# A change to a kernel

A Trainium2 kernel in raw Bass. Each change is traced through the code before it is run; then its result is given, and at the end why.

## The inputs

From the reference program:

~~~python
D_MODEL = 2048
BATCH = 1
SEQ = 512
DEPTH = 1
DEC_BATCH = 1
DEC_SEQ = 256
PAST_LEN = 128
ATTN_HEADS = 16
ATTN_HEAD_DIM = 128
ATTN_WIDTH = ATTN_HEADS * ATTN_HEAD_DIM
DILATED_PATTERNS = ((128, 1), (512, 4), (2048, 16))
N_BUCKETS = 32
BUCKET_MAX_DIST = 1024
SSM_HEADS = 32
SSM_HEAD_DIM = 64
SSM_WIDTH = SSM_HEADS * SSM_HEAD_DIM
SSM_GROUPS = 4
SSM_HEADS_PER_GROUP = SSM_HEADS // SSM_GROUPS
SSM_STATE = 128
CONV_WIDTH = 5
CHUNK = 128
CONV_CH = SSM_WIDTH + 2 * SSM_GROUPS * SSM_STATE
MIX_WIDTH = ATTN_WIDTH + SSM_WIDTH
IN_COLS = 4 * ATTN_WIDTH + SSM_WIDTH + CONV_CH + 2 * SSM_HEADS
EPS = 1e-6
kernel_name = "hybrid_dilated_attn_ssd_encoder"
_drawn_inputs = setup_inputs
def setup_inputs(seed: int = 0) -> dict:
    key = jax.random.key(seed)
    ks = jax.random.split(key, 16)
    f32 = jnp.float32
    dt0 = jnp.exp(jax.random.uniform(ks[8], (DEPTH, SSM_HEADS), f32) * (math.log(0.1) - math.log(0.001))
                  + math.log(0.001))
    dt1 = jnp.exp(jax.random.uniform(ks[9], (DEPTH, SSM_HEADS), f32) * (math.log(0.1) - math.log(0.001))
                  + math.log(0.001))
    return {
        "x_prompt": jax.random.normal(ks[0], (BATCH, SEQ, D_MODEL), f32),
        "x_sample": jax.random.normal(ks[1], (DEC_BATCH, DEC_SEQ, D_MODEL), f32),
        "pre_norm_g": 1.0 + 0.1 * jax.random.normal(ks[2], (DEPTH, D_MODEL), f32),
        "w_in": jax.random.normal(ks[3], (DEPTH, D_MODEL, IN_COLS), f32) * D_MODEL ** -0.5,
        "rel_bias_table": 0.5 * jax.random.normal(ks[4], (N_BUCKETS, ATTN_HEADS), f32),
        "attn_norm_g": 1.0 + 0.1 * jax.random.normal(ks[5], (DEPTH, ATTN_WIDTH), f32),
        "conv_w": jax.random.normal(ks[6], (DEPTH, CONV_WIDTH, CONV_CH), f32) * CONV_WIDTH ** -0.5,
        "conv_b": 0.02 * jax.random.normal(ks[7], (DEPTH, CONV_CH), f32),
        "dt_bias_fwd": dt0 + jnp.log(-jnp.expm1(-dt0)),
        "dt_bias_bwd": dt1 + jnp.log(-jnp.expm1(-dt1)),
        "a_log_fwd": jnp.log(jax.random.uniform(ks[10], (DEPTH, SSM_HEADS), f32, 1.0, 16.0)),
        "a_log_bwd": jnp.log(jax.random.uniform(ks[11], (DEPTH, SSM_HEADS), f32, 1.0, 16.0)),
        "d_skip": 1.0 + 0.1 * jax.random.normal(ks[12], (DEPTH, SSM_HEADS), f32),
        "ssm_norm_g": 1.0 + 0.1 * jax.random.normal(ks[13], (DEPTH, SSM_WIDTH), f32),
        "w_out": jax.random.normal(ks[14], (DEPTH, MIX_WIDTH, D_MODEL), f32) * MIX_WIDTH ** -0.5,
        "post_norm_g": 1.0 + 0.1 * jax.random.normal(ks[15], (DEPTH, D_MODEL), f32),
    }
def setup_inputs(seed=0):
    import zlib
    import numpy as np
    out = dict(_drawn_inputs(seed))
    spreads = {}
    factors = {'conv_b': 2.956}
    for name, (base, spread) in spreads.items():
        noise = np.random.default_rng([zlib.crc32(name.encode()), seed]).standard_normal(out[name].shape)
        drawn = base * np.exp(spread * noise) if base else spread * noise
        out[name] = __import__('jax').numpy.asarray(drawn.astype(out[name].dtype))
    for name, factor in factors.items():
        out[name] = (out[name] * factor).astype(out[name].dtype)
    return out
~~~

## The kernel

This version passes the check below. Parts that the changes do not touch are left out, as marked.

~~~python
import math
from contextlib import ExitStack
import numpy as np
import concourse.bass as bass
from concourse import mybir
P = 128
D_MODEL = 2048
SEQ, DEC_SEQ = 512, 256
T = SEQ + DEC_SEQ
HEADS, HEAD_DIM = 16, 128
WINDOWS = ((128, 1), (512, 4), (2048, 16))
N_BUCKETS, BUCKET_MAX_DIST = 32, 1024
SSM_HEADS, SSM_GROUPS = 32, 4
CONV_W = 5
# ... lines 15 to 17 left out
TT = T // P
PCH = SEQ // P
HALF_T = T // 2
KC = 4
NCH = KT // KC
SSM_TILES = 16
COL_Q, COL_K, COL_V, COL_ZA, COL_ZS, COL_XS, COL_B, COL_C, COL_DT = (
    0, 2048, 4096, 6144, 8192, 10240, 12288, 12800, 13312)
LOOP_COLS = (COL_V, COL_Q, COL_K, COL_ZA, COL_XS, COL_ZS)
V, Q, K, ZA, XS, ZS = range(6)
TILES = len(LOOP_COLS)
PRO_TILES = 2 * SSM_GROUPS + 1
PRO_CHUNKS = PRO_TILES * NCH
IT_CHUNKS = TILES * NCH
STRIP = SEQ + 3 * P
BROW = 1024
RUNS = []
# ... lines 35 to 40 left out
PAIRS = sum(r[3] for r in RUNS)
GRP = 4
STEPS = 32 // GRP
STEP_GROUPS = (4, 5, 6, 7, 0, 1, 2, 3)
NB = 4
NBW = D_MODEL // NB
UNITS = STEPS * NB
DVE_PER_PASS = 28
def t5_bucket(rel):
    nb = N_BUCKETS // 2
# ... lines 51 to 65 left out
def encoder(nc, x_prompt, x_sample, pre_g, w_in, rel_table, attn_g, conv_w, conv_b, dtb_f, dtb_b,
# ... lines 67 to 70 left out
    ds = bass.ds
    ctx = ExitStack()
    with ctx:
        def sb(name, shape, dt=f32):
            return ctx.enter_context(nc.sbuf_tensor(name, shape, dt))
        def sem(name):
            return ctx.enter_context(nc.semaphore(name))
        h_hi = sb("h_hi", [P, KT * T], f32r)
        h_lo = sb("h_lo", [P, KT * T], f32r)
        w_raw = sb("w_raw", [P, NCH, KC * P])
# ... lines 81 to 83 left out
        ident, tri_f, tri_b, stri_f, stri_b, ones = (sq_c[:, i * P:(i + 1) * P] for i in range(6))
        tri_incl, tri_strict = (tri_f, tri_b), (stri_f, stri_b)
        conv_cols = sb("conv_cols", [P, CONV_W * 24])
        vec_cols = sb("vec_cols", [P, 72])
        convb_cols, pre_cols, mix_cols = vec_cols[:, 0:24], vec_cols[:, 24:40], vec_cols[:, 40:72]
        skip_cols = sb("skip_cols", [P, SSM_TILES])
        loc_dt = sb("loc_dt", [P, 2 * TT * 64])
        loc_cols, dt_cols = loc_dt[:, 0:TT * 64], loc_dt[:, TT * 64:]
        coef = sb("coef", [P, PAIRS * 32])
        osq_sum = sb("osq_sum", [P, T])
        cur = sb("cur", [P, 128])
        tap_cur, bias_cur, skip_cur = cur[:, 0:5], cur[:, 5:6], cur[:, 6:7]
        coef_cur, loc_cur, dt_cur = cur[:, 8:36], cur[:, 36:60], cur[:, 60:84]
# ... lines 97 to 104 left out
        XW = T + 8
        xs_raw = carve(XW)
        qT, kT, vT, v_tok, za, xsT, zs = (carve(T) for _ in range(7))
        strip = carve(STRIP)
# ... lines 109 to 114 left out
        decay = carve(4 * T)
        er = carve(2 * T)
        cb = carve(PAIRS * P + 2 * T)
        x_tok = carve(T)
        conv = sqT
# ... lines 120 to 140 left out
        MG = GRP * T
        m_hi = [h_hi[:, i * MG:(i + 1) * MG] for i in range(2)]
        m_lo = [h_lo[:, i * MG:(i + 1) * MG] for i in range(2)]
        WG = GRP * NBW
        w2_hi = [h_hi[:, 2 * MG + i * WG:2 * MG + (i + 1) * WG] for i in range(2)]
        w2_lo = [h_lo[:, 2 * MG + i * WG:2 * MG + (i + 1) * WG] for i in range(2)]
        acc = stage[:, 0:TT * D_MODEL]
# ... lines 148 to 153 stand in the diff
        r_cur = sb("r_cur", [P, 2, TT])
        fin = sb("fin", [P, 3, TT])
        ps = ctx.enter_context(nc.psum_tensor("ps", [P, 8, 512], f32))
        x_in = [sem(f"x_in{t}") for t in range(TT)]
        small_in, hot_in, brow_out, strip_out = sem("small_in"), sem("hot_in"), sem("brow_out"), sem("strip_out")
        row_in = sem("row_in")
        x_squared, x_ms, x_root, x_rinv, x_scaled = (sem(n) for n in (
            "x_squared", "x_ms", "x_root", "x_rinv", "x_scaled"))
        cols_ready, cols_read, brow_ready, brow_read = (sem(n) for n in (
            "cols_ready", "cols_read", "brow_ready", "brow_read"))
        table_ones = sem("table_ones")
        xt_done, h_hi_done, h_lo_done = sem("xt_done"), sem("h_hi_done"), sem("h_lo_done")
        w_in_s = [sem(f"w_in{c}") for c in range(NCH)]
        w_hi_done, w_lo_done, w_used = sem("w_hi_done"), sem("w_lo_done"), sem("w_used")
        tile_done, tile_out = sem("tile_done"), sem("tile_out")
        pads = sem("pads")
        bc_conved, bc_silu, pcb_ready, pcb_read, cb_stored = (sem(n) for n in (
            "bc_conved", "bc_silu", "pcb_ready", "pcb_read", "cb_stored"))
        dt_out, dtt_ready, dt_exp_arg, dt_exp, a_exp, adt_ready = (sem(n) for n in (
            "dt_out", "dtt_ready", "dt_exp_arg", "dt_exp", "a_exp", "adt_ready"))
        cum_ready, loc_read, rows_read, coef_exp, coef_done = (sem(n) for n in (
            "cum_ready", "loc_read", "rows_read", "coef_exp", "coef_done"))
        rows_stored = sem("rows_stored")
        strip_in, decay_in, er_in, cb_in = sem("strip_in"), sem("decay_in"), sem("er_in"), sem("cb_in")
        scores_ready, sscores_ready, pt_ready, pts_ready, pv_ready, vt_ready = (sem(n) for n in (
            "scores_ready", "sscores_ready", "pt_ready", "pts_ready", "pv_ready", "vt_ready"))
        biased, negmax, probs_exp, normed, pt_out_act, pt_out_dve, pts_out = (sem(n) for n in (
            "biased", "negmax", "probs_exp", "normed", "pt_out_act", "pt_out_dve", "pts_out"))
        o_out, o_sq, att_gated, ua_stored, vt_out = (sem(n) for n in (
            "o_out", "o_sq", "att_gated", "ua_stored", "vt_out"))
        conved, xs_silu, xt_ready, xt_out, xsc_done, decay_arg, decay_exp, wmat_done = (sem(n) for n in (
            "conved", "xs_silu", "xt_ready", "xt_out", "xsc_done", "decay_arg", "decay_exp", "wmat_done"))
# ... lines 186 to 193 stand in the diff
            "ssum_ready", "stat_ready", "stat_read", "r_root", "r_ready", "part_ready", "acc_added"))
        xb_in = [sem(f"xb_in{i}") for i in range(3)]
        fin_sq, fin_ms, fin_root, fin_done, y_out = (sem(n) for n in (
            "fin_sq", "fin_ms", "fin_root", "fin_done", "y_out"))
        w_rows = w_in[0].rearrange("(k p) n -> p k n", p=P)
        w2_rows = w_out[0].rearrange("(k p) n -> p k n", p=P)
        chunk_of = lambda i, m: PRO_CHUNKS + IT_CHUNKS * i + m
# ... lines 201 to 203 left out
        def _(sp):
# ... lines 205 to 211 left out
            for t in range(TT):
                src = x_prompt[0, t * P:(t + 1) * P, :] if t < PCH else x_sample[0, (t - PCH) * P:(t - PCH + 1) * P, :]
                sp.dma_start(x_rows[t], src).then_inc(x_in[t], 16)
            sp.dma_start(table[0:32, :], rel_table).then_inc(hot_in, 16)
            sp.dma_start(hot, hots).then_inc(hot_in, 16)
            def load_w(n, col, c, width=P, waited=False):
                src = w_rows[:, c * KC:(c + 1) * KC, ds(col, width)]
# ... lines 219 to 254 left out
            def load_strip(i):
                if not isinstance(i, int):
                    sp.wait_ge(biased, 6 * i)
                sp.dma_start(strip, strip_scr[ds(i * P, P), :]).then_inc(strip_in, 16)
            def iteration(i, a):
                for m in range(IT_CHUNKS):
                    j, c = divmod(m, NCH)
                    if m == NCH and a is not None:
                        sp.wait_ge(w_lo_done, chunk_of(i, m) - NCH + 1)
# ... lines 264 to 274 left out
            for m in range(16, IT_CHUNKS):
                j, c = divmod(m, NCH)
                load_w(chunk_of(0, m), LOOP_COLS[j], c)
            sp.wait_ge(rows_stored, 32)
            sp.wait_ge(cb_stored, 16 * SSM_GROUPS)
            with sp.Fori(0, HEADS - 1) as a:
# ... lines 281 to 290 stand in the diff
                sp.dma_start(u_raw.rearrange("p (k t) -> p k t", k=GRP),
                             u_scr[g0 * P:(g0 + GRP) * P, :].rearrange("(k p) t -> p k t", p=P)).then_inc(u_in, 16)
            def load_w2(u):
                if u >= 2:
                    sp.wait_ge(w2_lo_done, u - 1)
                s, nb = divmod(u, NB)
# ... lines 297 to 307 stand in the diff
            def x_src(t):
                return x_prompt[0, t * P:(t + 1) * P, :] if t < PCH else x_sample[0, (t - PCH) * P:(t - PCH + 1) * P, :]
            for t in range(3):
                sp.dma_start(x_back[t], x_src(t)).then_inc(xb_in[t], 16)
            for t in range(TT):
                sp.wait_ge(fin_done, t + 1)
                dst = y_prompt[0, t * P:(t + 1) * P, :] if t < PCH else y_sample[0, (t - PCH) * P:(t - PCH + 1) * P, :]
                sp.dma_start(dst, acc[:, t * D_MODEL:(t + 1) * D_MODEL]).then_inc(y_out, 16)
# ... lines 316 to 319 left out
        def _(pe):
# ... lines 321 to 419 left out
            def slot(s, a, i):
# ... lines 421 to 499 left out
                if a is not None and s == 11:
                    pe.wait_ge(y_gated, a + 1)
                if i is not None and s == 10:
                    pe.wait_ge(tile_out, tile_of(i, V) + 1)
# ... lines 504 to 508 left out
                    for half, bank in ((0, 7), (1, 4)):
# ... lines 510 to 513 left out
                        last.then_inc(vt_ready, 1)
# ... lines 515 to 519 left out
                        dt_transposes()
                    if a is None and s == 4:
                        dt_cumulate()
                    slot(s, a, i)
# ... lines 524 to 552 stand in the diff
                act.wait_ge(x_in[t], 16)
                if t:
                    act.wait_ge(x_squared, t)
                nc.scalar.activation(x_junk, x_rows[t], ACT.Square, accum_out=ssq[:, t:t + 1]).then_inc(x_squared, 1)
# ... lines 557 to 562 left out
            def split_hi(n, c, tile):
# ... lines 564 to 569 left out
                nc.scalar.activation(w_hi[:, c, :], w_raw[:, c, :], ACT.Copy).then_inc(w_hi_done, 1)
            def tile_ready(tile):
                act.wait_ge(tile_done, tile + 1)
            def tile_into(tile, parity, dst, func=ACT.Copy, scale=1.0):
                nc.scalar.activation(dst.rearrange("p (b t) -> p b t", b=2),
                                     ps[:, 2 * parity:2 * parity + 2, 0:HALF_T], func, scale=scale
                                     ).then_inc(tile_out, 1)
# ... lines 577 to 581 left out
            def silu(dst, src, done):
                nc.scalar.activation(dst[:, 0:SEQ], src[:, 0:SEQ], ACT.Silu)
                nc.scalar.activation(dst[:, SEQ:T], src[:, SEQ + 4:T + 4], ACT.Silu).then_inc(done, 1)
            act.wait_ge(cols_read, 2)
            for k in range(KT):
                act.wait_ge(xt_done, k + 1)
                nc.scalar.activation(h_hi[:, k * T:(k + 1) * T].rearrange("p (b t) -> p b t", b=2),
                                     ps[:, 2 * (k % 4):2 * (k % 4) + 2, 0:HALF_T], ACT.Copy,
                                     scale=pre_cols[:, k:k + 1]).then_inc(h_hi_done, 1)
# ... lines 591 to 612 left out
            def store_cb(g):
                act.wait_ge(pcb_read, 5 * g + 5)
                act.dma_start(cb_scr[ds(g * P, P), :], cb).then_inc(cb_stored, 16)
# ... lines 616 to 621 left out
            for s in range(2):
                for m in (2 * s + 4, 2 * s + 5):
                    split_hi(dt_n + m, m % NCH, PRO_TILES - 1 + m // NCH)
                if s == 1:
# ... lines 626 to 628 left out
                    silu(bcT[1], bc_conv[1], bc_silu)
                    tile_ready(PRO_TILES - 1)
                    for b in range(2):
                        out = nc.scalar.activation(dtT[:, b * HALF_T:(b + 1) * HALF_T], ps[0:64, b, 0:HALF_T], ACT.Copy)
                        if b:
                            out.then_inc(dt_out, 1)
# ... lines 635 to 640 stand in the diff
                    for t in range(PCH):
                        nc.scalar.activation(probs[:, t * SEQ:(t + 1) * SEQ], probs[:, t * SEQ:(t + 1) * SEQ], ACT.Exp,
                                             bias=nmx[:, t:t + 1], accum_out=lsum[:, t:t + 1]).then_inc(probs_exp, 1)
                if i is None and s == 0:
# ... lines 645 to 648 left out
                if a is not None and s == 1:
                    act.wait_ge(negmax, 2 * a + 2)
                    for t in range(2):
                        nc.scalar.activation(probs_s[:, t * DEC_SEQ:(t + 1) * DEC_SEQ],
                                             probs_s[:, t * DEC_SEQ:(t + 1) * DEC_SEQ], ACT.Exp,
                                             bias=nmx[:, PCH + t:PCH + t + 1],
                                             accum_out=lsum[:, PCH + t:PCH + t + 1]).then_inc(probs_exp, 1)
# ... lines 656 to 660 left out
                if i is not None and s == 3:
                    tile_ready(tile_of(i, Q))
                    if a is not None:
                        act.wait_ge(sscores_ready, a + 1)
                    tile_into(tile_of(i, Q), 0, qT, scale=HEAD_DIM ** -0.5)
# ... lines 666 to 673 stand in the diff
                    act.wait_ge(pv_ready, 2 * a + 2)
                    nc.scalar.activation(oT[:, SEQ:T], ps[:, 6, 0:DEC_SEQ], ACT.Copy).then_inc(o_out, 1)
                    act.wait_ge(o_out, 2 * a + 2)
                    act.wait_ge(xs_silu, a + 1)
                    nc.scalar.activation(sqT[:, 0:T], oT, ACT.Square).then_inc(o_sq, 1)
                if i is not None and s == 5:
                    tile_ready(tile_of(i, K))
                    tile_into(tile_of(i, K), 1, kT)
                if a is not None and s == 5:
                    for half, bank in ((0, 7), (1, 4)):
                        act.wait_ge(xt_ready, 2 * a + half + 1)
                        nc.scalar.activation(x_tok[:, half * HALF_T:(half + 1) * HALF_T], ps[:, bank, 0:HALF_T],
# ... lines 686 to 694 stand in the diff
                if a is not None and s == 8:
                    act.wait_ge(ua_stored, 16 * a + 16)
                if i is not None and s == 9:
                    tile_ready(tile_of(i, XS))
# ... lines 699 to 701 left out
                if i is not None and s == 10:
                    for half, bank in ((0, 7), (1, 4)):
                        act.wait_ge(vt_ready, 2 * i + half + 1)
                        nc.scalar.activation(v_tok[:, half * HALF_T:(half + 1) * HALF_T], ps[:, bank, 0:HALF_T],
                                             ACT.Copy).then_inc(vt_out, 1)
                if a is not None and s == 10:
                    act.wait_ge(y_gated, a + 1)
                    act.dma_start(u_scr[ds((a + HEADS) * P, P), :], y).then_inc(ys_stored, 16)
# ... lines 710 to 712 left out
            def dt_step(s):
                if s == 0:
                    act.wait_ge(row_in, 64)
                    nc.scalar.activation(a_row, a_row, ACT.Exp).then_inc(a_exp, 1)
                    act.wait_ge(dt_exp_arg, 1)
                    nc.scalar.activation(du, du, ACT.Exp).then_inc(dt_exp, 1)
                if s == 4:
                    act.wait_ge(cum_ready, 2)
                    nc.scalar.activation(loc_rows[:, 0:SEQ], ps[0:64, 5, :], ACT.Copy).then_inc(rows_read, 1)
                    nc.scalar.activation(loc_rows[:, SEQ:T], ps[0:64, 6, 0:DEC_SEQ], ACT.Copy).then_inc(rows_read, 1)
                    act.wait_ge(rows_read, 2)
                    nc.scalar.activation(er_rows, loc_rows, ACT.Exp).then_inc(rows_read, 1)
# ... lines 725 to 728 left out
                    nc.scalar.activation(coef[:, :], ps[:, 7, 0:PAIRS * 32], ACT.Exp).then_inc(coef_exp, 1)
            def iteration(i, a, final=False):
                for s in range(2 * TILES):
                    for m in (2 * s + 4, 2 * s + 5):
                        if not (final and m >= IT_CHUNKS):
                            split_hi(chunk_of(i, m), m % NCH, tile_of(i, m // NCH))
# ... lines 735 to 766 stand in the diff
                for nb in range(NB):
                    u = s * NB + nb
                    if u + 1 < UNITS:
                        w2_split(u + 1)
# ... lines 771 to 777 stand in the diff
                                     accum_out=fin[:, 0, t:t + 1]).then_inc(fin_sq, 1)
                act.wait_ge(fin_ms, t + 1)
                nc.scalar.activation(fin[:, 2, t:t + 1], fin[:, 1, t:t + 1], ACT.Sqrt).then_inc(fin_root, 1)
        @block.vector
        def _(dve):
            seq = [0, 0]
            def did(ins):
                ins.then_inc(dve_seq, 1)
                seq[1] += 1
            def settle():
                dve.wait_ge(dve_seq, seq[0] + seq[1])
            def copy(dst, src):
                return nc.vector.tensor_copy(dst, src)
# ... lines 791 to 793 left out
            copy(conv_cols[:, :], ps[:, 0, 0:120]).then_inc(cols_read, 1)
            copy(vec_cols[:, :], ps[:, 0, 128:200]).then_inc(cols_read, 1)
            for n in range(2):
                dve.wait_ge(brow_ready, n + 1)
                copy(brow[:, n * 512:(n + 1) * 512], ps[0:16, 1 + n, :]).then_inc(brow_read, 1)
            dve.wait_ge(x_squared, TT)
            nc.vector.tensor_scalar(ssq, ssq, 1.0 / D_MODEL, EPS, ALU.mult, ALU.add).then_inc(x_ms, 1)
# ... lines 801 to 824 left out
            def convolve(dst, src, tap, bias, done):
                W = T + 4
                did(nc.vector.tensor_scalar(dst[:, 0:W], src[:, 0:W], tap(0), bias, ALU.mult, ALU.add))
                for k in range(1, CONV_W):
                    settle()
                    ins = nc.vector.scalar_tensor_tensor(dst[:, 0:W], src[:, k:k + W], tap(k), dst[:, 0:W],
                                                         ALU.mult, ALU.add)
                    if k < CONV_W - 1:
                        did(ins)
                    else:
                        ins.then_inc(done, 1)
            def bc_conv_step(g):
                taps = conv_cols[:, :].rearrange("p (k t) -> p k t", k=CONV_W)
# ... lines 838 to 846 left out
            def cb_out(g, sample):
                own = cb[:, PAIRS * P:].rearrange("p (d c n) -> p d c n", d=2, c=TT)
# ... lines 849 to 891 left out
            def tt(out, a, b, op):
                did(nc.vector.tensor_tensor(out, a, b, op))
            def dt_step(s):
                if s == 0:
# ... lines 896 to 922 left out
                    nc.vector.scalar_tensor_tensor(
                        per_chunk(adt), per_chunk(dt_cols[:, :]), -1.0,
                        a_row.unsqueeze(1).broadcast_to([P, TT, 64]), ALU.mult, ALU.mult).then_inc(adt_ready, 1)
                if s == 4:
                    dve.wait_ge(cum_ready, 1)
                    copy(loc_cols[:, :], ps[:, 4, 0:W6]).then_inc(loc_read, 1)
                    dve.wait_ge(coef_exp, 1)
                    coef3 = coef[:, :].rearrange("p (r h) -> p r h", h=32)
                    dt3 = dt_cols[:, :].rearrange("p (c n) -> p c n", c=TT)
                    for d, lc, sc0, n, pair0 in RUNS:
                        tt(coef3[:, pair0:pair0 + n, :], coef3[:, pair0:pair0 + n, :],
# ... lines 934 to 955 stand in the diff
                            out=probs[:, t * SEQ:(t + 1) * SEQ], in0=ps[:, 4 + t, :], in1=strip[:, o:o + SEQ],
                            scale=1.0, scalar=-3e38, op0=ALU.add, op1=ALU.max,
                            accum_out=mx[:, t:t + 1]).then_inc(biased, 1)
                    dve.wait_ge(biased, 6 * a + 4)
                    nc.vector.tensor_scalar(nmx[:, 0:4], mx[:, 0:4], -1.0, None, ALU.mult).then_inc(negmax, 1)
                if s == 1:
                    dve.wait_ge(sscores_ready, a + 1)
                    dve.wait_ge(probs_exp, 6 * a + 4)
                    did(nc.vector.reciprocal(rinv[:, 0:4], lsum[:, 0:4]))
                    for t in range(2):
                        o = SEQ - P - t * P
                        nc.vector.tensor_tensor_reduce(
                            out=probs_s[:, t * DEC_SEQ:(t + 1) * DEC_SEQ],
                            in0=ps[:, 4, t * DEC_SEQ:(t + 1) * DEC_SEQ], in1=strip[:, o:o + DEC_SEQ],
                            scale=1.0, scalar=-3e38, op0=ALU.add, op1=ALU.max,
                            accum_out=mx[:, 4 + t:5 + t]).then_inc(biased, 1)
                    dve.wait_ge(biased, 6 * a + 6)
                    nc.vector.tensor_scalar(nmx[:, 4:6], mx[:, 4:6], -1.0, None, ALU.mult).then_inc(negmax, 1)
                    settle()
                    for t in range(PCH):
                        nc.vector.tensor_scalar(probs[:, t * SEQ:(t + 1) * SEQ], probs[:, t * SEQ:(t + 1) * SEQ],
                                                rinv[:, t:t + 1], None, ALU.mult).then_inc(normed, 1)
                if s == 2:
                    dve.wait_ge(probs_exp, 6 * a + 6)
                    did(nc.vector.reciprocal(rinv[:, 4:6], lsum[:, 4:6]))
                    settle()
                    for t in range(2):
                        nc.vector.tensor_scalar(probs_s[:, t * DEC_SEQ:(t + 1) * DEC_SEQ],
                                                probs_s[:, t * DEC_SEQ:(t + 1) * DEC_SEQ],
                                                rinv[:, 4 + t:5 + t], None, ALU.mult).then_inc(normed, 1)
# ... lines 986 to 993 stand in the diff
                    settle()
                    nc.vector.tensor_tensor(oT, oT, za, ALU.mult).then_inc(att_gated, 1)
                if s == 5:
                    dve.wait_ge(xt_out, 2 * a + 2)
                    dve.wait_ge(pv_ready, 2 * a + 1)
                    cc = coef_cur.rearrange("p (r h) -> p r h", h=2)
                    for n_run, (d, lc, sc0, n, pair0) in enumerate(RUNS):
                        ins = nc.vector.tensor_tensor(
                            xsc[:, pair0 * P:(pair0 + n) * P].rearrange("p (r n) -> p r n", n=64),
                            x_tok[:, sc0 * P:(sc0 + n) * P].rearrange("p (r n) -> p r n", n=64),
# ... lines 1004 to 1027 stand in the diff
                    dve.wait_ge(er_in, 32 * a + 32)
                    for d, bp, bs, p0, p1, q0 in ((0, 5, 6, P, SEQ, P), (1, 7, 4, 0, SEQ - P, 0)):
                        dve.wait_ge(off_ready, 2 * a + d + 1)
                        tt(ytmp[:, p0:p1], ps[:, bp, p0:p1], er[:, d * T + p0:d * T + p1], ALU.mult)
                        nc.vector.tensor_tensor(ytmp[:, SEQ + q0:SEQ + q0 + P], ps[:, bs, q0:q0 + P],
                                                er[:, d * T + SEQ + q0:d * T + SEQ + q0 + P], ALU.mult
# ... lines 1034 to 1040 left out
                if s == 9:
# ... lines 1042 to 1046 left out
                    dve.wait_ge(tile_out, PRO_TILES + TILES * a + ZS + 1)
                    nc.vector.tensor_tensor(y, y, zs, ALU.mult).then_inc(y_gated, 1)
                if s == 11:
                    dve.wait_ge(ys_stored, 16 * a + 16)
            def iteration(i, a, final=False):
                for s in range(2 * TILES):
                    for m in (2 * s + 4, 2 * s + 5):
                        if not (final and m >= IT_CHUNKS):
                            split_lo(chunk_of(i, m), m % NCH)
# ... lines 1056 to 1061 stand in the diff
                seq[:] = [start + DVE_PER_PASS * a, 0]
                iteration(a + 1, a)
# ... lines 1064 to 1085 stand in the diff
                        copy(ssum, osq_sum[:, :]).then_inc(ssum_ready, 1)
                dve.wait_ge(m_hi_done, GRP * s + k + 1)
                kt = STEP_GROUPS[s] * GRP + k
# ... lines 1089 to 1097 stand in the diff
                                        1.0 / (GRP * P if s < 4 else D_MODEL), EPS, ALU.mult, ALU.add
                                        ).then_inc(stat_read, 1)
                dve.wait_ge(r_root, s + 1)
                nc.vector.reciprocal(r_cur[:, s % 2, :], r_cur[:, s % 2, :]).then_inc(r_ready, 1)
                dve.wait_ge(r_ready, s + 1)
                for nb in range(NB):
                    u = s * NB + nb
                    if u + 1 < UNITS:
                        w2_split(u + 1)
                    if s + 1 < STEPS:
# ... lines 1108 to 1115 stand in the diff
            for t in range(TT):
                row = acc[:, t * D_MODEL:(t + 1) * D_MODEL]
                dve.wait_ge(fin_sq, t + 1)
                nc.vector.tensor_scalar(fin[:, 1, t:t + 1], fin[:, 0, t:t + 1], 1.0 / D_MODEL, EPS, ALU.mult, ALU.add
                                        ).then_inc(fin_ms, 1)
                did(nc.vector.tensor_tensor(row, row, g_row, ALU.mult))
# ... lines 1122 to 1149 left out
~~~

## The check

Each version is built for the chip and then run in the instruction-level simulator with its race detector on. The run must end, and the outputs must be finite and agree with the reference within bounds. A version can fail by a data race, a semaphore race, a deadlock, NaN or inf, wrong values, a read of memory that it has not written, or a refusal by the build. The simulator fills memory that was never written with NaN and refuses most reads of bytes that still belong to an earlier tile.

## Change 1, to the kernel above

~~~diff
--- before.py
+++ after.py
@@ -148,6 +148,9 @@
         w2_raw = [stage[:, TT * D_MODEL + i * WG:TT * D_MODEL + (i + 1) * WG] for i in range(2)]
         u_raw = stage[:, TT * D_MODEL + 2 * WG:TT * D_MODEL + 2 * WG + MG]
         usq = stage[:, TT * D_MODEL + 2 * WG + MG:TT * D_MODEL + 2 * WG + 2 * MG]
+        w2_first = w_raw[:, :, :].rearrange("p a b -> p (a b)")
+        u_first = [vT, qT, kT, strip[:, 0:T]]
+        usq_first = xs_raw[:, 0:T]
         ssum = loc_dt[:, :]
         g_row = w_raw[:, :, :].rearrange("p a b -> p (a b)")
         x_back = [stage[:, TT * D_MODEL + i * D_MODEL:TT * D_MODEL + (i + 1) * D_MODEL] for i in range(3)]
@@ -186,8 +189,10 @@
         off_ready, off_read, diag_ready, y_gated, ys_stored = (sem(n) for n in (
             "off_ready", "off_read", "diag_ready", "y_gated", "ys_stored"))
         dve_seq = sem("dve_seq")
+        u_first_in = [sem(f"u_first_in{k}") for k in range(GRP)]
         u_in, w2_in = sem("u_in"), [sem(f"w2_in{i}") for i in range(2)]
         g_in = sem("g_in")
+        usq_added = sem("usq_added")
         usq_done, m_hi_done, m_lo_done, w2_hi_done, w2_lo_done = (sem(n) for n in (
             "usq_done", "m_hi_done", "m_lo_done", "w2_hi_done", "w2_lo_done"))
         ssum_ready, stat_ready, stat_read, r_root, r_ready, part_ready, acc_added = (sem(n) for n in (
@@ -281,10 +286,26 @@
                 iteration(a + 1, a)
             sp.wait_ge(y_gated, HEADS - 1)
             reload(HEADS - 1)
+            sp.wait_ge(w_lo_done, PRO_CHUNKS + IT_CHUNKS * HEADS)
+            sp.dma_start(w2_first.rearrange("p (k n) -> p k n", k=GRP),
+                         w2_rows[:, STEP_GROUPS[0] * GRP:(STEP_GROUPS[0] + 1) * GRP, 0:NBW]).then_inc(w2_in[0], 16)
+            sp.wait_ge(ys_stored, 16 * (SSM_TILES - 1))
+            for k in range(GRP):
+                if k == 0:
+                    sp.wait_ge(vt_ready, 2 * HEADS)
+                if k == 1:
+                    sp.wait_ge(scores_ready, PCH * HEADS)
+                    sp.wait_ge(sscores_ready, HEADS)
+                if k == 3:
+                    sp.wait_ge(biased, 6 * HEADS)
+                row = (STEP_GROUPS[0] * GRP + k) * P
+                sp.dma_start(u_first[k], u_scr[row:row + P, :]).then_inc(u_first_in[k], 16)
             sp.wait_ge(ua_stored, 16 * HEADS)
             sp.wait_ge(ys_stored, 16 * SSM_TILES)
+            sp.wait_ge(m_lo_done, GRP)
+            sp.wait_ge(w2_lo_done, 1)
             def load_u(s):
-                if s:
+                if s > 1:
                     sp.wait_ge(m_lo_done, GRP * s)
                     sp.wait_ge(ssum_ready, s)
                 g0 = STEP_GROUPS[s] * GRP
@@ -297,11 +318,12 @@
                 k0 = STEP_GROUPS[s] * GRP
                 sp.dma_start(w2_raw[u % 2].rearrange("p (k n) -> p k n", k=GRP),
                              w2_rows[:, k0:k0 + GRP, nb * NBW:(nb + 1) * NBW]).then_inc(w2_in[u % 2], 16)
-            load_u(0)
+            load_w2(1)
+            load_u(1)
             sp.dma_start(g_row, post_g.partition_broadcast(P).rearrange("p a b -> p (a b)")).then_inc(g_in, 16)
-            for u in range(UNITS):
+            for u in range(2, UNITS):
                 load_w2(u)
-                if u % NB == 2 and u // NB + 1 < STEPS:
+                if u > NB and u % NB == 2 and u // NB + 1 < STEPS:
                     load_u(u // NB + 1)
             sp.wait_ge(w2_lo_done, UNITS)
             sp.wait_ge(m_lo_done, GRP * STEPS)
@@ -524,29 +546,53 @@
             iteration(0, None)
             with pe.Fori(0, HEADS - 1) as a:
                 iteration(a + 1, a)
+            def part(step, par, unit, nb, t, waits=()):
+                for k in range(GRP):
+                    for p, (m, w) in enumerate(((m_hi, w2_hi), (m_hi, w2_lo), (m_lo, w2_hi))):
+                        last = nc.tensor.matmul(
+                            ps[:, t, :], m[par][:, k * T + t * P:k * T + (t + 1) * P],
+                            w[nb % 2][:, k * NBW:(k + 1) * NBW],
+                            start=(k == 0 and p == 0), stop=(k == GRP - 1 and p == 2))
+                last.then_inc(part_ready, 1)
+            def sums_of_squares(step):
+                pe.wait_ge(ssum_ready, step + 1)
+                for t in range(TT):
+                    last = nc.tensor.matmul(ps[:, 6, t:t + 1], ssum[:, t * P:(t + 1) * P], ones[:, 0:1],
+                                            start=True, stop=True)
+                last.then_inc(stat_ready, 1)
+            def out_unit(step, par, unit, nb):
+                pe.wait_ge(w2_lo_done, unit + 1)
+                for t in range(TT):
+                    pe.wait_ge(acc_added, (unit - 1) * TT + (t + 1))
+                    part(step, par, unit, nb, t)
+            def out_pair(pair):
+                for par in range(2):
+                    step = pair * 2 + par
+                    if not (isinstance(step, int) and step == 0):
+                        sums_of_squares(step)
+                        pe.wait_ge(m_lo_done, GRP * step + GRP)
+                    for nb in range(NB):
+                        unit = pair * (2 * NB) + (par * NB + nb)
+                        if not (isinstance(unit, int) and unit == 0):
+                            out_unit(step, par, unit, nb)
             for s in range(2 * TILES):
                 slot(s, HEADS - 1, None)
-            with pe.Fori(0, STEPS // 2) as pair:
-                for par in range(2):
-                    step = pair * 2 + par
-                    pe.wait_ge(ssum_ready, step + 1)
-                    for t in range(TT):
-                        last = nc.tensor.matmul(ps[:, 6, t:t + 1], ssum[:, t * P:(t + 1) * P], ones[:, 0:1],
-                                                start=True, stop=True)
-                    last.then_inc(stat_ready, 1)
-                    pe.wait_ge(m_lo_done, GRP * step + GRP)
-                    for nb in range(NB):
-                        unit = pair * (2 * NB) + (par * NB + nb)
-                        pe.wait_ge(w2_lo_done, unit + 1)
-                        for t in range(TT):
-                            pe.wait_ge(acc_added, unit * TT + (t + 1))
-                            for k in range(GRP):
-                                for p, (m, w) in enumerate(((m_hi, w2_hi), (m_hi, w2_lo), (m_lo, w2_hi))):
-                                    last = nc.tensor.matmul(
-                                        ps[:, t, :], m[par][:, k * T + t * P:k * T + (t + 1) * P],
-                                        w[nb % 2][:, k * NBW:(k + 1) * NBW],
-                                        start=(k == 0 and p == 0), stop=(k == GRP - 1 and p == 2))
-                            last.then_inc(part_ready, 1)
+                if s == 5:
+                    pe.wait_ge(tile_out, PRO_TILES + TILES * HEADS)
+                    pe.wait_ge(m_lo_done, GRP)
+                    pe.wait_ge(w2_lo_done, 1)
+                    part(0, 0, 0, 0, 0)
+                    part(0, 0, 0, 0, 1)
+                if s == 7:
+                    part(0, 0, 0, 0, 2)
+                if s == 9:
+                    part(0, 0, 0, 0, 3)
+            sums_of_squares(0)
+            part(0, 0, 0, 0, 4)
+            part(0, 0, 0, 0, 5)
+            out_pair(0)
+            with pe.Fori(1, STEPS // 2) as pair:
+                out_pair(pair)
         @block.scalar
         def _(act):
             for t in range(TT):
@@ -635,6 +681,12 @@
             act.wait_ge(dt_out, 1)
             nc.scalar.activation(cur[0:1, 120:121], cur[0:1, 114:115], ACT.Copy).then_inc(tile_out, 1)
             store_cb(last)
+            def silu_of_xs(a):
+                act.wait_ge(conved, a + 1)
+                silu(xsT, conv, xs_silu)
+            def exp_of_decays(a):
+                act.wait_ge(decay_arg, a + 1)
+                nc.scalar.activation(decay, decay, ACT.Exp).then_inc(decay_exp, 1)
             def step(s, a, i):
                 if a is not None and s == 0:
                     act.wait_ge(negmax, 2 * a + 1)
@@ -666,8 +718,8 @@
                 if a is not None and s == 3:
                     act.wait_ge(pts_ready, a + 1)
                     nc.scalar.activation(pT_s, ps[:, 4, :], ACT.Copy).then_inc(pts_out, 1)
-                    act.wait_ge(conved, a + 1)
-                    silu(xsT, conv, xs_silu)
+                    if i is not None:
+                        silu_of_xs(a)
                 if a is not None and s == 4:
                     act.wait_ge(pv_ready, 2 * a + 1)
                     nc.scalar.activation(oT[:, 0:SEQ], ps[:, 5, :], ACT.Copy).then_inc(o_out, 1)
@@ -686,9 +738,8 @@
                                              ACT.Copy).then_inc(xt_out, 1)
                     act.wait_ge(att_gated, a + 1)
                     act.dma_start(u_scr[ds(a * P, P), :], oT).then_inc(ua_stored, 16)
-                if a is not None and s == 6:
-                    act.wait_ge(decay_arg, a + 1)
-                    nc.scalar.activation(decay, decay, ACT.Exp).then_inc(decay_exp, 1)
+                if a is not None and i is not None and s == 6:
+                    exp_of_decays(a)
                 if i is not None and s == 7:
                     tile_ready(tile_of(i, ZA))
                     tile_into(tile_of(i, ZA), 0, za, func=ACT.Silu)
@@ -735,32 +786,47 @@
                     if a is None:
                         dt_step(s)
                     step(s, a, i)
+                    if final and s == 10:
+                        silu_of_xs(i)
+                        exp_of_decays(i)
             iteration(0, None)
             with act.Fori(0, HEADS - 2) as a:
                 iteration(a + 1, a)
             iteration(HEADS - 1, HEADS - 2, final=True)
-            for s in range(2 * TILES):
-                step(s, HEADS - 1, None)
             def w2_split(u):
                 act.wait_ge(w2_in[u % 2], 16 * (u // 2 + 1))
                 if u >= 2:
                     act.wait_ge(part_ready, TT * (u - 1))
-                nc.scalar.activation(w2_hi[u % 2], w2_raw[u % 2], ACT.Copy).then_inc(w2_hi_done, 1)
+                nc.scalar.activation(w2_hi[u % 2], w2_raw[u % 2] if u else w2_first, ACT.Copy).then_inc(w2_hi_done, 1)
+            def m_split_first(k):
+                act.wait_ge(u_first_in[k], 16)
+                kt = STEP_GROUPS[0] * GRP + k
+                nc.scalar.activation(m_hi[0][:, k * T:(k + 1) * T], u_first[k], ACT.Copy,
+                                     scale=mix_cols[:, kt:kt + 1]).then_inc(m_hi_done, 1)
+                if k == 0:
+                    return
+                act.wait_ge(usq_added, k)
+                nc.scalar.activation(usq_first, u_first[k], ACT.Square).then_inc(usq_done, 1)
+            for s in range(2 * TILES):
+                step(s, HEADS - 1, None)
+                if s == 0:
+                    w2_split(0)
+                if s == 1:
+                    m_split_first(0)
+                if s == 3:
+                    for k in range(1, GRP):
+                        m_split_first(k)
             def m_split(s, k):
                 if k == 0:
-                    act.wait_ge(u_in, 16 * (s + 1))
+                    act.wait_ge(u_in, 16 * s)
                     if s >= 2:
                         act.wait_ge(part_ready, TT * NB * (s - 1))
                     if s < 4:
-                        if s:
-                            act.wait_ge(ssum_ready, s)
+                        act.wait_ge(ssum_ready, s)
                         nc.scalar.activation(usq, u_raw, ACT.Square).then_inc(usq_done, 1)
                 kt = STEP_GROUPS[s] * GRP + k
                 nc.scalar.activation(m_hi[s % 2][:, k * T:(k + 1) * T], u_raw[:, k * T:(k + 1) * T], ACT.Copy,
                                      scale=mix_cols[:, kt:kt + 1]).then_inc(m_hi_done, 1)
-            for k in range(GRP):
-                m_split(0, k)
-            w2_split(0)
             for s in range(STEPS):
                 act.wait_ge(stat_read, s + 1)
                 nc.scalar.activation(r_cur[:, s % 2, :], r_cur[:, s % 2, :], ACT.Sqrt).then_inc(r_root, 1)
@@ -771,7 +837,7 @@
                     if s + 1 < STEPS:
                         m_split(s + 1, nb)
             for t in range(TT):
-                act.wait_ge(acc_added, TT * UNITS + t + 1)
+                act.wait_ge(acc_added, TT * (UNITS - 1) + t + 1)
                 if t:
                     act.wait_ge(fin_sq, t)
                 nc.scalar.activation(usq[:, 0:D_MODEL], acc[:, t * D_MODEL:(t + 1) * D_MODEL], ACT.Square,
@@ -934,22 +1000,56 @@
                            dt3[:, sc0:sc0 + n, 32 * d:32 * d + 32], ALU.mult)
                     dve.wait_ge(loc_read, 1)
                     settle()
+            def columns_ahead(a):
+                taps = conv_cols[:, :].rearrange("p (k t) -> p k t", k=CONV_W)
+                did(copy(tap_cur, taps[:, :, ds(a, 1)].rearrange("p k t -> p (k t)")))
+                did(copy(bias_cur, convb_cols[:, ds(a, 1)]))
+                did(copy(skip_cur, skip_cols[:, ds(a, 1)]))
+                columns_of_heads(a)
+            def columns_of_heads(a):
+                did(copy(coef_cur.rearrange("p (r h) -> p r h", h=2),
+                         coef[:, :].rearrange("p (r h) -> p r h", h=32)[:, :, ds(a * 2, 2)]))
+                for dst, src in ((loc_cur, loc_cols), (dt_cur, dt_cols)):
+                    for d in range(2):
+                        did(copy(dst[:, 12 * d:12 * d + 12].rearrange("p (h c) -> p c h", h=2),
+                                 src[:, :].rearrange("p (c n) -> p c n", c=TT)[:, :, ds(a * 2 + 32 * d, 2)]))
+            def convolve_xs(a):
+                dve.wait_ge(tile_out, PRO_TILES + TILES * a + XS + 1)
+                convolve(conv, xs_raw, lambda k: tap_cur[:, k:k + 1], bias_cur, conved)
+            def decay_exponents(a):
+                dve.wait_ge(decay_in, 16 * a + 16)
+                dv = decay.rearrange("p (r n) -> p r n", n=P)
+                tt(dv, dv, loc_cur.unsqueeze(2).broadcast_to([P, 24, P]), ALU.subtract)
+                settle()
+                nc.vector.tensor_scalar(decay, decay, 0.0, None, ALU.min).then_inc(decay_arg, 1)
+            def weights_in_chunks(a):
+                dve.wait_ge(decay_exp, a + 1)
+                dv = decay.rearrange("p (r n) -> p r n", n=P)
+                tt(dv, dv, dt_cur.unsqueeze(2).broadcast_to([P, 24, P]), ALU.mult)
+                settle()
+                dve.wait_ge(cb_in, 16 * a + 16)
+                for d in range(2):
+                    part = decay[:, 2 * T * d:2 * T * (d + 1)].rearrange("p (h n) -> p h n", h=2)
+                    own = cb[:, PAIRS * P + T * d:PAIRS * P + T * (d + 1)]
+                    tt(part, part, own.unsqueeze(1).broadcast_to([P, 2, T]), ALU.mult)
+                settle()
+                nc.vector.tensor_tensor(decay[:, 0:2 * T], decay[:, 0:2 * T], decay[:, 2 * T:4 * T], ALU.add
+                                        ).then_inc(wmat_done, 1)
             def step(s, a, i):
                 if a is None:
                     return
-                if s == 0:
+                if s == 0 and i is None:
+                    dve.wait_ge(scores_ready, PCH * a + PCH)
+                    dve.wait_ge(strip_in, 16 * a + 16)
+                if s == 0 and i is not None:
                     taps = conv_cols[:, :].rearrange("p (k t) -> p k t", k=CONV_W)
                     did(copy(tap_cur, taps[:, :, ds(a, 1)].rearrange("p k t -> p (k t)")))
                     did(copy(bias_cur, convb_cols[:, ds(a, 1)]))
                     did(copy(skip_cur, skip_cols[:, ds(a, 1)]))
                     dve.wait_ge(scores_ready, PCH * a + PCH)
                     dve.wait_ge(strip_in, 16 * a + 16)
-                    did(copy(coef_cur.rearrange("p (r h) -> p r h", h=2),
-                             coef[:, :].rearrange("p (r h) -> p r h", h=32)[:, :, ds(a * 2, 2)]))
-                    for dst, src in ((loc_cur, loc_cols), (dt_cur, dt_cols)):
-                        for d in range(2):
-                            did(copy(dst[:, 12 * d:12 * d + 12].rearrange("p (h c) -> p c h", h=2),
-                                     src[:, :].rearrange("p (c n) -> p c n", c=TT)[:, :, ds(a * 2 + 32 * d, 2)]))
+                    columns_of_heads(a)
+                if s == 0:
                     for t in range(PCH):
                         o = SEQ - P - t * P
                         nc.vector.tensor_tensor_reduce(
@@ -986,8 +1086,8 @@
                     for b in (2, 3):
                         dve.wait_ge(pt_ready, 4 * a + b + 1)
                         copy(pT[:, b * SEQ:(b + 1) * SEQ], ps[:, 4 + b, :]).then_inc(pt_out_dve, 1)
-                    dve.wait_ge(tile_out, PRO_TILES + TILES * a + XS + 1)
-                    convolve(conv, xs_raw, lambda k: tap_cur[:, k:k + 1], bias_cur, conved)
+                    if i is not None:
+                        convolve_xs(a)
                 if s == 4:
                     dve.wait_ge(o_sq, a + 1)
                     tt(osq_sum[:, :], osq_sum[:, :], sqT[:, 0:T], ALU.add)
@@ -1004,24 +1104,10 @@
                             coef_cur[:, 2 * pair0:2 * (pair0 + n)].unsqueeze(2).broadcast_to([P, 2 * n, 64]),
                             ALU.mult)
                     ins.then_inc(xsc_done, 1)
-                    dve.wait_ge(decay_in, 16 * a + 16)
-                    dv = decay.rearrange("p (r n) -> p r n", n=P)
-                    tt(dv, dv, loc_cur.unsqueeze(2).broadcast_to([P, 24, P]), ALU.subtract)
-                    settle()
-                    nc.vector.tensor_scalar(decay, decay, 0.0, None, ALU.min).then_inc(decay_arg, 1)
-                if s == 6:
-                    dve.wait_ge(decay_exp, a + 1)
-                    dv = decay.rearrange("p (r n) -> p r n", n=P)
-                    tt(dv, dv, dt_cur.unsqueeze(2).broadcast_to([P, 24, P]), ALU.mult)
-                    settle()
-                    dve.wait_ge(cb_in, 16 * a + 16)
-                    for d in range(2):
-                        part = decay[:, 2 * T * d:2 * T * (d + 1)].rearrange("p (h n) -> p h n", h=2)
-                        own = cb[:, PAIRS * P + T * d:PAIRS * P + T * (d + 1)]
-                        tt(part, part, own.unsqueeze(1).broadcast_to([P, 2, T]), ALU.mult)
-                    settle()
-                    nc.vector.tensor_tensor(decay[:, 0:2 * T], decay[:, 0:2 * T], decay[:, 2 * T:4 * T], ALU.add
-                                            ).then_inc(wmat_done, 1)
+                    if i is not None:
+                        decay_exponents(a)
+                if s == 6 and i is not None:
+                    weights_in_chunks(a)
                 if s == 7:
                     dve.wait_ge(xs_silu, a + 1)
                     did(nc.vector.tensor_scalar(y, xsT, skip_cur, None, ALU.mult))
@@ -1056,6 +1142,13 @@
                     if a is None:
                         dt_step(s)
                     step(s, a, i)
+                    if final and s == 9:
+                        dve.wait_ge(y_gated, i)
+                        columns_ahead(i)
+                        settle()
+                        convolve_xs(i)
+                        decay_exponents(i)
+                        weights_in_chunks(i)
             iteration(0, None)
             start = seq[1]
             with dve.Fori(0, HEADS - 2) as a:
@@ -1064,22 +1157,40 @@
                 assert seq[1] == DVE_PER_PASS, seq[1]
             seq[:] = [0, start + DVE_PER_PASS * (HEADS - 2)]
             iteration(HEADS - 1, HEADS - 2, final=True)
+            def w2_split(u):
+                dve.wait_ge(w2_hi_done, u + 1)
+                nc.vector.tensor_tensor(w2_lo[u % 2], w2_raw[u % 2] if u else w2_first, w2_hi[u % 2].bitcast(f32),
+                                        ALU.subtract).then_inc(w2_lo_done, 1)
+            def m_split_first(k):
+                dve.wait_ge(m_hi_done, k + 1)
+                kt = STEP_GROUPS[0] * GRP + k
+                nc.vector.scalar_tensor_tensor(
+                    m_lo[0][:, k * T:(k + 1) * T], u_first[k], mix_cols[:, kt:kt + 1],
+                    m_hi[0][:, k * T:(k + 1) * T].bitcast(f32), ALU.mult, ALU.subtract).then_inc(m_lo_done, 1)
+                if k == 0:
+                    nc.vector.tensor_tensor(ssum, u_first[0], u_first[0], ALU.mult).then_inc(usq_added, 1)
+                else:
+                    dve.wait_ge(usq_done, k)
+                    dve.wait_ge(usq_added, k)
+                    ins = nc.vector.tensor_tensor(ssum, ssum, usq_first, ALU.add)
+                    ins.then_inc(ssum_ready if k == GRP - 1 else usq_added, 1)
             for s in range(2 * TILES):
                 step(s, HEADS - 1, None)
+                if s == 0:
+                    w2_split(0)
+                if s == 1:
+                    m_split_first(0)
+                if s == 3:
+                    for k in range(1, GRP):
+                        m_split_first(k)
             dve.wait_ge(ua_stored, 16 * HEADS)
-            dve.wait_ge(ys_stored, 16 * SSM_TILES)
-            for t in range(TT):
-                nc.vector.memset(acc[:, t * D_MODEL:(t + 1) * D_MODEL], 0.0).then_inc(acc_added, 1)
-            def w2_split(u):
-                dve.wait_ge(w2_hi_done, u + 1)
-                nc.vector.tensor_tensor(w2_lo[u % 2], w2_raw[u % 2], w2_hi[u % 2].bitcast(f32), ALU.subtract
-                                        ).then_inc(w2_lo_done, 1)
+            dve.wait_ge(m_lo_done, GRP)
+            dve.wait_ge(m_hi_done, GRP)
             def m_split(s, k):
                 if k == 0:
-                    if s:
-                        dve.wait_ge(stat_ready, s)
+                    dve.wait_ge(stat_ready, s)
                     if s < 4:
-                        dve.wait_ge(usq_done, s + 1)
+                        dve.wait_ge(usq_done, GRP - 1 + s)
                         nc.vector.tensor_reduce(ssum, usq.rearrange("p (k t) -> p t k", k=GRP),
                                                 AX.X, ALU.add).then_inc(ssum_ready, 1)
                     else:
@@ -1089,9 +1200,6 @@
                 nc.vector.scalar_tensor_tensor(
                     m_lo[s % 2][:, k * T:(k + 1) * T], u_raw[:, k * T:(k + 1) * T], mix_cols[:, kt:kt + 1],
                     m_hi[s % 2][:, k * T:(k + 1) * T].bitcast(f32), ALU.mult, ALU.subtract).then_inc(m_lo_done, 1)
-            for k in range(GRP):
-                m_split(0, k)
-            w2_split(0)
             for s in range(STEPS):
                 dve.wait_ge(stat_ready, s + 1)
                 nc.vector.tensor_scalar(r_cur[:, s % 2, :], ps[:, 6, 0:TT],
@@ -1108,8 +1216,12 @@
                         m_split(s + 1, nb)
                     for t in range(TT):
                         dve.wait_ge(part_ready, u * TT + t + 1)
-                        dve.wait_ge(acc_added, 6 * (s * NB) + t + 1)
                         o = t * D_MODEL + nb * NBW
+                        if s == 0:
+                            nc.vector.tensor_scalar(acc[:, o:o + NBW], ps[:, t, :], r_cur[:, 0, t:t + 1], None,
+                                                    ALU.mult).then_inc(acc_added, 1)
+                            continue
+                        dve.wait_ge(acc_added, TT * (u - NB) + t + 1)
                         nc.vector.scalar_tensor_tensor(acc[:, o:o + NBW], ps[:, t, :], r_cur[:, s % 2, t:t + 1],
                                                        acc[:, o:o + NBW], ALU.mult, ALU.add).then_inc(acc_added, 1)
             dve.wait_ge(g_in, 16)
~~~

### Trace

1. The hunks in order.
 - Aliases: `w2_first` on `w_raw` (4*4*128 = 2048 wide, since `g_row` shares it with D_MODEL), `u_first` on vT, qT, kT and strip, `usq_first` on xs_raw.
 - Semaphores: `u_first_in[0..3]`, `usq_added`.
 - SP queue: early loads of unit 0 and step 0, `load_w2(1)`, `load_u(1)`, and the loop from u=2.
 - PE: `part`, `sums_of_squares`, `out_unit`, `out_pair`; five placements of unit 0 inside the last head's slots.
 - ACT: silu and exp of the last head move to step 10 of the final iteration; first splits move into the tail.
 - DVE: columns, convolution, decay and weights of the last head move after s==9 of the final iteration; the first accumulation overwrites, so the memset goes.

2. `load_w2` of step 0. `w_raw` is overwritten after `sp.wait_ge(w_lo_done, PRO_CHUNKS + IT_CHUNKS * HEADS)`. The last chunk has index PRO_CHUNKS + 24*16 - 1, so this is every lo split. The lo split reads `w_raw` and, by the `w2_split` pattern, follows the hi split. Closed. `w2_in[0]` gets 16 here; u=2 gives 32, and `w2_split(u)` waits 16*(u//2+1): 16 for u=0, 32 for u=2. `load_w2(2)` waits `w2_lo_done` 1. Matches. `g_row` also overwrites `w_raw`; it is issued after `w2_lo_done >= 1`, when both readers of `w2_first` are done.

3. The destinations `w2_hi[0]`, `m_hi[0]` lie in `h_hi`. `m_hi[0]` covers columns 0 to 4T, `w2_hi[0]` starts at 8T. Do the projections still read them? The last head's projections run in `iteration(15, 14)` on PE. The ACT write `w2_split(0)` happens at tail s=0, after `act.wait_ge(negmax, 2a+1)` with a=15, i.e. 31. That needs `scores_ready` 64 on DVE, which PE increments in slot work for head 15. Whether those slots lie after the last projection matmul depends on omitted lines 421 to 499. ACT also drained every tile in `iteration(15,14)`: at s=11 the ZS tile, by `tile_ready(ZS)` in the omitted lines 710 to 712; `tile_done` counts finished tiles, and the ZS tile is the last. Tail operations on ACT come after that, so no projection read of h remains. DVE writes follow `w2_hi_done`. Closed for h.

4. `u_first` sources. Order is STEP_GROUPS[0]=4, so rows 16 to 19: ssm rows of heads 0 to 3 (`u_scr[(a+HEADS)*P]`). `ys_stored >= 16*15` is waited. Fifteen increments of 16 on one semaphore from ACT queue DMAs: could the sixteenth be in flight and fill the count? The sixteenth store is issued at tail s==10, after ACT passes `m_split_first` at tail s=1 and 3, which wait on these loads. So no. DVE's s==11 wait of `ys_stored` in between also bounds it.

5. vT after `vt_ready >= 32`: the transposes of V for head 15. Good. qT and kT after `scores_ready` 64 and `sscores_ready` 16. PE reads are then done, if nothing else uses them. strip after `biased` 96. The k==3 load waits for tail s=1 `biased` increments; DVE at s=1 reaches these without k=3. ACT k=1..3 at s==3; no cycle: SP is blocked at k=1 until `sscores_ready` 16, which PE gives early in the tail. xs_raw: `usq_first` is written at ACT tail s=3, last read by `convolve_xs(15)` on DVE. ACT's final `silu_of_xs(15)` waited `conved` 16, so ordered.

6. Does ACT's XS tile for head 15 clash? It is written to `xs_raw` at step s==9 of `iteration(15,14)`; DVE's `convolve_xs(15)` waits `tile_out` PRO_TILES + 6*15 + 5, which is that tile. `conv = sqT`. Head 14's last use of `sqT` is the o square (written by ACT and read by DVE at s=4), before s=9 on DVE, which waited `o_sq`. Closed. `xsT` is written by `silu_of_xs(15)` on ACT in s==10: head 14's readers are PE transposes (ACT waited `xt_ready`) and DVE `y = xsT*skip` at s=7, earlier than DVE's `conved`. ACT waits for `conved` 16. Closed.

7. Tail sqT: ACT at s==4 tail writes `sqT` with Square after `xs_silu` 16, done. `convolve(...)` count order fine. `decay`: head 14's reader is PE, through wmat. `decay_in` for 15 is loaded by `reload(HEADS - 1)` after `y_gated >= 15`; DVE also waits `y_gated` 15, its own increment at s==9. No cycle: ACT s==10 waits on `y_gated` 15, then silu. SP reload comes after the Fori, whose body needs IT_CHUNKS of loads for iteration 15; those wait on `w_lo_done`. DVE blocks in `convolve_xs`/`decay_exponents` at s==9, before its splits of s=10, 11; final skips m>=24, and m=2s+4 reaches 24 at s=10, so no splits remain. ACT likewise. SP has all chunks released. Closed.

8. ACT at s==10: `exp_of_decays` precedes the ZS tile at s==11; DVE s==9 extra uses only XS of 15 (tile 5, drained at s 9). DVE `weights_in_chunks` needs `decay_exp` 16 from ACT s==10, and `cb_in` 256 from `reload`. Does `reload`, or the `er_in`, `strip_in` loads, wait on `biased`? `load_strip` waits `biased` 6*i = 90, met. PE in iteration 15 at s=10 waits `y_gated` and `tile_out`, the latter met by ACT's tile drains at s=1 and s=7, earlier than the silu. The last ZS tile follows. No cycle.

9. `columns_ahead(15)` overwrites `coef_cur`, `loc_cur`, `dt_cur`, `skip_cur` after s==9. Head 14's readers are on DVE: `skip_cur` at s=7, `coef_cur` at s=5. The settled counts and `y_gated` 15 cover completion. `seq` has been reset to a plain number, so settles count correctly, and the Fori body keeps `DVE_PER_PASS`, since i is not None there: 3 + 5 + ... as before. Closed.

10. PSUM for unit 0. Bank 0 and 1 matmuls at s==5 wait `tile_out` PRO_TILES+96, all tiles drained, so parity banks 0 to 3 are free. Parts 2, 3 use banks 2, 3: also free. Banks 4 and 5 and `sums_of_squares(0)` in bank 6 come after slot s=11. Their last readers: bank 6 and 5 for `off_ready` d=0, banks 7 and 4 for d=1, and the diag product, whose DVE readers sit at s=8 and 9. PE reaches `sums_of_squares(0)` after `pe.wait_ge(y_gated, a + 1)` under `a is not None and s == 11`, a=15, so 16. DVE then has read everything of banks 4 to 7. `ssum_ready` 1 precedes it. Closed.

11. `ssum = loc_dt[:, :]` is written at tail s=1 by `m_split_first(0)`. `loc_cols`/`dt_cols` were last read by `columns_ahead(15)` on DVE, settled; width 2*6*64 = 768 = T. The former s==0 copies are skipped when i is None. Closed. `usq_added` chain: k=0 gives 1; k=1 waits 1, ACT also waits `usq_added >= 1` before rewriting `usq_first`. k=1 ACT: it only needs the first add; k=2 waits 2, after the add that reads it. Closed.

12. Counts. `usq_done` becomes 3, then s=1 gives 4: `GRP - 1 + s` = 4. `ssum_ready` step 0 gives 1, and `u_in` 16*s with load_u(1) as first. `acc_added`: u=0 waits none; unit 1 PE waits `(unit-1)*6+t+1` = t+1. DVE at s=1, u=4: TT*0+t+1, own write of unit 0. Final 6*31+t+1 is right. SP loop: u=2 skips load_u(1); u=6 loads step 2.

13. `stage` aliasing: acc, w2_raw, u_raw and usq overlap working buffers. `load_w2(1)`/`load_u(1)` wait `ua_stored` 256, `ys_stored` 256, `m_lo_done` 4, `w2_lo_done` 1. The head's buffers lie in carve. PE's reads of them end before `y_gated` 16, hence before `ys_stored`. DVE's acc writes at u=0 wait `part_ready` and `stat_ready`, after all. DVE s==11 waited `ys_stored`; it also waits `ua_stored`. ACT's usq write follows `u_in`. The ACT square of oT at s==4 is bounded by `o_sq`. `usq_first` reads are bounded by DVE's `ssum_ready` and SP: does `load_u(1)` order after DVE's last read of `usq_first`? SP waits `m_lo_done` 4, not `ssum_ready`; but `ys_stored` 256 follows `y_gated` 16, which DVE issues at s==9 after the last add on its in-order queue; the s==5 settle and later semaphore chains make it far earlier, and PE/ACT never pass it. Whether completion is semaphore-carried is a question. DVE starts `y_gated` after many waits on its own queue, and PE waits `ssum_ready` only later. The overlap with xs_raw matters only if `u_raw` or `w2_raw` covers it; the carve offsets are left out. The Trainium skill states VectorE is strict FIFO, so the earlier add finishes before the later `y` multiply.

14. Forecast: every traced hazard closes. The riskiest access is the early overwrite of `h_hi` by `w2_split(0)`, closed by the ZS drain behind `tile_ready`; the residual doubt is the omitted carve layout and PE slots. A pass is expected.

Verdict before the run: it passes the check (chance of passing: 70 in 100).

### Result

The version passed the check.

## Why change 1 passed

A near version deadlocked:

~~~text
DeadlockException: Deadlock detected!
simulate(): machine quiescent with 52 timeline(s) still parked — deadlock:
  core 0 I-2868: parked on SemWait { wait: SyncWait { sync_type: semaphore, id: 207, ant_name: Some("acc_added"), wait_mode: sem_ge_imm, wait_value: Some(1), wait_reg: None }, receive_overhead_ns: 29 }
  core 0 I-2886: parked on Device
~~~

From that version to this one:

~~~diff
--- before.py
+++ after.py
@@ -819,5 +819,5 @@
             def m_split(s, k):
                 if k == 0:
-                    act.wait_ge(u_in, 16 * (s + 1))
+                    act.wait_ge(u_in, 16 * s)
                     if s >= 2:
                         act.wait_ge(part_ready, TT * NB * (s - 1))
~~~

Step 0's operands now arrive through `u_first_in`, so `u_in` counts only steps 1 and later. `load_u(1)` brings it to 16 and `load_u(2)` to 32. `act.wait_ge(u_in, 16 * s)` asks 16 for step 1, which `load_u(1)` meets.

The near version asked 32 there. That needs `load_u(2)`, issued at u = 6 under `u > NB and u % NB == 2`, after `load_w2` has waited for `w2_lo_done` 3 at u = 4. ACT reaches `m_split(1, 0)` in unit 0, right after `w2_split(1)`. Parked there, it never squares step 1's `usq`. DVE stays at `dve.wait_ge(usq_done, GRP - 1 + s)`, value 4, before its unit 0 accumulation, so `acc_added` stays 0. PE in `out_unit` for unit 1, t = 0, waits (1 - 1) * 6 + 1 = 1. That is the printed wait on `acc_added` of 1; the message names no engine, so PE is likely. SP stops at `load_w2(4)`, since `w2_lo_done` is 2, which closes the cycle.

The deciding rule comes from the code: a wait must count only increments that are issued without the waiter's progress past that wait. The message confirms the stop. The simulator pass does not settle a chip run (not run).

The trace in hindsight. The forecast was right. Step 12 decided it with "`u_in` 16*s with load_u(1) as first", though it did not follow what one more increment would block.

Step 1 is false: "five placements of unit 0 inside the last head's slots"; four parts stand there, two at s = 5 and one each at 7 and 9, and parts 4 and 5 follow the loop.

Step 8 is false: "PE in iteration 15 at s=10 waits `y_gated` and `tile_out`"; the `y_gated` wait is under `s == 11`.

Step 13 infers completion from "strict FIFO"; the Trainium skill's VectorE page says an instruction not held may start before earlier ones finish, so that reason does not show the add finished when the `y` multiply starts. Its "s==5 settle" does not exist in the tail either: the printed settle there moved into `decay_exponents`, which runs there under `if i is not None`.

Step 10 places the DVE readers at "s=8 and 9"; the printed reads of the `off_ready` banks stand under `if s == 7`. They still come before `y_gated`, so its conclusion is not changed.

Steps 3, 10 and 13 lean on left-out lines. For the simulator, the pass settles the doubts about carve layout and slots.

To carry over. When a first transfer moves to its own semaphore, recount every remaining wait on the old one from its new first increment, and check that the load supplying each count is not itself held behind the waiter.
